# A change to a kernel

A Trainium2 kernel in raw Bass. Each change is traced through the code before it is run; then its result is given, and at the end why.

## The inputs

From the reference program:

~~~python
D_MODEL = 1024
BATCH = 1
SEQ = 1024
DEPTH = 1
DEC_BATCH = 8
DEC_SEQ = 1
PAST_LEN = 2048
PAGE_SIZE = 128
HEAD_DIM = 64
DIL_GROUPS = ((128, 1), (512, 4), (2048, 16))
N_GROUPS = 3
HEADS_PER_GROUP = 4
N_DIL_HEADS = N_GROUPS * HEADS_PER_GROUP
DIL_WIDTH = N_DIL_HEADS * HEAD_DIM
DIL_OUT = HEADS_PER_GROUP * HEAD_DIM
BLOCK = 128
POOL_WINDOWS = (2, 4, 8, 16)
POOL_GROUP = 128
POOL_WIDTH = POOL_GROUP * len(POOL_WINDOWS)
POOL_STATE = max(POOL_WINDOWS) - 1
MEM_LEN = 256
MEM_HEADS = 4
MEM_HEAD_DIM = 128
MEM_WIDTH = MEM_HEADS * MEM_HEAD_DIM
N_BUCKETS = 32
MAX_DISTANCE = 2048
D_FF = 2816
N_BRANCH = 3
IN_COLS = 3 * DIL_WIDTH + POOL_WIDTH + MEM_WIDTH + N_BRANCH * D_MODEL
EPS = 1e-6
NEG_INF = -1e30
kernel_name = "hybrid_dilated_pool_memory_decoder_step"
_drawn_inputs = setup_inputs
def setup_inputs(seed: int = 0) -> dict:
    key = jax.random.key(seed)
    ks = iter(jax.random.split(key, 40))
    f32 = jnp.float32
    def nrm(shape, scale):
        return jax.random.normal(next(ks), shape, f32) * scale
    def gain(shape):
        return 1.0 + nrm(shape, 0.1)
    D = D_MODEL
    inp = {}
    inp["x_prompt"] = nrm((BATCH, SEQ, D), 1.0)
    inp["x_sample"] = nrm((DEC_BATCH, DEC_SEQ, D), 1.0)
    for g, (win, dil) in enumerate(DIL_GROUPS):
        inp["cache_win%d_kv" % g] = nrm((DEPTH, DEC_BATCH, min(win, PAST_LEN), 2, HEADS_PER_GROUP, HEAD_DIM), 1.0)
    inp["state_pool"] = nrm((DEPTH, DEC_BATCH, POOL_STATE, POOL_WIDTH), 1.0)
    inp["cache_mem_kv"] = nrm((DEPTH, DEC_BATCH, MEM_LEN, 2, MEM_HEADS, MEM_HEAD_DIM), 1.0)
    inp["mem_prompt"] = nrm((BATCH, MEM_LEN, D), 1.0)
    inp["rel_bias"] = nrm((N_BUCKETS, N_DIL_HEADS), 0.5)
    inp["g_ffn1"] = gain((DEPTH, D))
    inp["w1_gate"] = nrm((DEPTH, D, D_FF), D ** -0.5)
    inp["w1_up"] = nrm((DEPTH, D, D_FF), D ** -0.5)
    inp["w1_down"] = nrm((DEPTH, D_FF, D), D_FF ** -0.5)
    inp["g_mix"] = gain((DEPTH, D))
    inp["w_in"] = nrm((DEPTH, D, IN_COLS), D ** -0.5)
    inp["w_pool"] = nrm((DEPTH, len(POOL_WINDOWS), POOL_GROUP, POOL_GROUP), POOL_GROUP ** -0.5)
    inp["pool_scale"] = gain((DEPTH, POOL_WIDTH))
    inp["g_mem"] = gain((DEPTH, D))
    inp["w_mem_kv"] = nrm((DEPTH, D, 2 * MEM_WIDTH), D ** -0.5)
    inp["w_oa"] = nrm((DEPTH, DIL_OUT, D), DIL_OUT ** -0.5)
    inp["w_ob"] = nrm((DEPTH, POOL_WIDTH, D), POOL_WIDTH ** -0.5)
    inp["w_oc"] = nrm((DEPTH, MEM_WIDTH, D), MEM_WIDTH ** -0.5)
    inp["w_out"] = nrm((DEPTH, D, D), D ** -0.5)
    inp["g_ffn2"] = gain((DEPTH, D))
    inp["w2_gate"] = nrm((DEPTH, D, D_FF), D ** -0.5)
    inp["w2_up"] = nrm((DEPTH, D, D_FF), D ** -0.5)
    inp["w2_down"] = nrm((DEPTH, D_FF, D), D_FF ** -0.5)
    inp["g_final"] = gain((D,))
    return inp
def setup_inputs(seed=0):
    import zlib
    import numpy as np
    out = dict(_drawn_inputs(seed))
    spreads = {}
    factors = {}
    for name, (base, spread) in spreads.items():
        noise = np.random.default_rng([zlib.crc32(name.encode()), seed]).standard_normal(out[name].shape)
        drawn = base * np.exp(spread * noise) if base else spread * noise
        out[name] = __import__('jax').numpy.asarray(drawn.astype(out[name].dtype))
    for name, factor in factors.items():
        out[name] = (out[name] * factor).astype(out[name].dtype)
    return out
~~~

## The kernel

This version passes the check below. Parts that the changes do not touch are left out, as marked.

~~~python
from contextlib import ExitStack
import math
import numpy as np
import concourse.bass as bass
from concourse import mybir
F32 = mybir.dt.float32
F32R = mybir.dt.float32r
ALU = mybir.AluOpType
ACT = mybir.ActivationFunctionType
AX_X = mybir.AxisListType.X
P = 128
D = 1024
SEQ = 1024
NS = 8
T = SEQ + NS
KD = D // P
CHUNKS = ((0, 352), (352, 352), (704, 328))
NCH = len(CHUNKS)
CH = CHUNKS[0][1]
TB = SEQ // P
F = 2816
EPS = 1e-6
G_FFN1, G_MIX, G_MEM, G_FFN2, G_FINAL = range(5)
GAIN_ROWS = 5 * KD
NPOOL = 4
class Count:
    def __init__(self, eng, sem, base=0):
        self.eng, self.sem, self.base, self.n = eng, sem, base, 0
    def then_wait(self, ins):
        self.n += 1
        ins.then_inc(self.sem, 1)
        self.eng.wait_ge(self.sem, self.base + self.n)
SEMS = []
def clear_semaphores(nc, keep=()):
    nc.clear_and_free_semaphores([sem for sem in SEMS if sem not in keep])
    SEMS[:] = keep
    nc.all_engine_barrier()
class Stage:
    def __init__(self, nc, name):
        self.nc, self.name, self.ctx = nc, name, ExitStack()
    def __enter__(self):
        return self
    def __exit__(self, *e):
        return self.ctx.__exit__(*e)
    def sbuf(self, name, shape, dt=F32):
        return self.ctx.enter_context(self.nc.sbuf_tensor(f"{self.name}_{name}", shape, dt))
    def sem(self, name):
# ... lines 48 to 55 stand in the diff
    return slice(0, CHUNKS[c][1])
class Stream:
    def __init__(self, nc, ctx):
        self.raw = ctx.enter_context(nc.sbuf_tensor("stream_raw", [P, KD, 2 * P], F32))
        self.high, self.low = ([ctx.enter_context(nc.sbuf_tensor(f"stream_{part}{t}", [P, KD, P], F32R))
                                for t in range(2)] for part in ("high", "low"))
        self.arrived = nc.alloc_semaphore("stream_arrived")
        self.rounded = nc.alloc_semaphore("stream_rounded")
        self.split = nc.alloc_semaphore("stream_split")
        self.base = 0
    def load(self, sp, n, w, col, i=None):
        if not isinstance(n, int) or n > 0:
            sp.wait_ge(self.split, 2 * n)
        first = col if i is None else col(i)
        sp.dma_start(self.raw[:, :, :], w[:, :, bass.ds(first, 2 * P)]).then_inc(self.arrived, 16)
    def load_all(self, sp, pairs, w, cols, then):
        with sp.Fori(1, pairs) as i:
            self.load(sp, self.base + i, w, cols, i)
        if then is not None:
            self.load(sp, self.base + pairs, *then)
    def split_high(self, act, n, t):
        act.wait_ge(self.arrived, 16 * (n + 1))
        act.activation(self.high[t][:, :, :], self.raw[:, :, t * P:(t + 1) * P], ACT.Copy).then_inc(self.rounded, 1)
    def split_low(self, dve, n, t):
        dve.wait_ge(self.rounded, n * 2 + (t + 1))
        dve.tensor_tensor(self.low[t][:, :, :], self.raw[:, :, t * P:(t + 1) * P], self.high[t][:, :, :].bitcast(F32),
                          ALU.subtract).then_inc(self.split, 1)
class Parts:
    def __init__(self, st, m, which):
        self.m, self.which = m, which
        self.high = st.sem("part_high")
        self.low = st.sem("part_low")
    def gain(self, k):
        return self.m.gain[:, self.which * KD + k:self.which * KD + k + 1]
    def scalar_high(self, act, k, c):
        act.activation(self.m.uh[:, k, chunk(c)], self.m.x[:, k, chunk(c)], ACT.Copy,
                       scale=self.gain(k)).then_inc(self.high, 1)
    def vector_low(self, dve, count, k, c):
        dve.wait_ge(self.high, count)
        dve.scalar_tensor_tensor(self.m.ul[:, k, chunk(c)], self.m.x[:, k, chunk(c)], self.gain(k),
                                 self.m.uh[:, k, chunk(c)].bitcast(F32), ALU.mult, ALU.subtract).then_inc(self.low, 1)
BIAS_BLOCK = 4
def load_tokens(nc, m, i, gains, first, early):
    with Stage(nc, "load") as st:
        tok = st.sbuf("tok", [P, TB + 1, D])
        junk = st.sbuf("junk", [P, 2, D])
        stat = st.sbuf("stat", [P, 3, TB + 1])
        diag = st.sbuf("diag", [P, 2, P])
        grow = st.sbuf("grow", [GAIN_ROWS + NPOOL, P])
        rel = st.sbuf("rel", [32, NG * HG])
        hot = st.sbuf("hot", [32, 2, NG, REACH + 1])
# ... lines 107 to 124 left out
        block = st.block()
# ... lines 126 to 288 left out
    def __init__(self, st, m, which, banks, sq=None, ssum=None):
# ... lines 290 to 341 left out
class Rights:
    SHAPE = (P, 2 * (len(ORDER) - 1), K2 * QW)
    def __init__(self, st, m, which, side="left"):
        self.m, self.which = m, which
        with m.nc.sbuf_tensor(f"{st.name}_rights_full", self.SHAPE, F32, side=side) as self.extra_full:
            pass
        self.space = ExitStack()
        self.extra = self.space.enter_context(m.nc.sbuf_tensor(f"{st.name}_rights", self.SHAPE, F32R, side=side))
# ... lines 350 to 460 left out
class Lefts:
    def __init__(self, st, m, w_gate, w_up, entry):
# ... lines 463 to 466 left out
        stream = [m.stream.high, m.stream.low]
# ... lines 468 to 473 left out
        self.base = m.raw_base
    def block(self, row, k_half):
        return self.m.stream.raw[:, k_half * K2:(k_half + 1) * K2, row * P:(row + 1) * P]
# ... lines 477 to 485 left out
    def arrived(self, engine, q):
        engine.wait_ge(self.m.raw_in, 16 * (self.base + q + 1))
# ... lines 488 to 513 left out
ROUNDS = (5, 3, 2, 1, 6, 7, 4)
# ... lines 515 to 594 left out
class Rounds:
    RING = 6
    STEPS = len(ROUNDS) * PAIRS
    GROUPS = 2 * HO
# ... lines 599 to 602 left out
    def __init__(self, st, m, pieces):
        self.m, self.pieces = m, pieces
        shape = [P, self.RING, WIDE]
        with m.nc.sbuf_tensor(f"{st.name}_left_raw", shape, F32) as self.left_raw:
# ... lines 607 to 610 left out
        with m.nc.sbuf_tensor(f"{st.name}_right_raw", shape, F32) as self.right_raw:
# ... lines 612 to 652 left out
        half, block = self.X_ORDER[n]
# ... lines 654 to 705 left out
        half, block = INTO[ROUNDS[r]]
# ... lines 707 to 714 left out
class Seam:
    BANKS = (3, 4, 5, 6)
    WHOLE = [(o, n, (0, 1)) for m_half, n in ((0, 0), (0, 1), (1, 1)) for o in range(m_half * HO, m_half * HO + HO)]
    FIRST = [(o, 0, (0,)) for o in range(HO, KD)]
# ... lines 719 to 737 left out
    def block(self, t, o, n, js):
        whole = t[:, o, :].rearrange("p (j n c) -> p j n c", j=2, n=2)
        return whole[:, js[0]:js[-1] + 1, n, :]
# ... lines 741 to 753 left out
        act.activation(self.block(self.m.uh, o, n, js), self.block(self.m.x, o, n, js), ACT.Copy, scale=self.gain(o)
                       ).then_inc(self.high, 1)
# ... lines 756 to 776 left out
    def tensor(self, pe, c):
        u, self.unit = self.unit, self.unit + 1
        before = len(self.WHOLE + self.FIRST)
        if u == 0:
            pe.wait_ge(self.low, before)
        if u == 1:
            pe.wait_ge(self.low, before + HO)
        if u == 1:
            pe.wait_ge(self.summed, before - 2)
# ... lines 786 to 826 left out
class Finish(Rounds):
# ... lines 828 to 939 left out
    def turn(self, pe, b, ks):
        before = self.GROUPS * (len(ROUNDS) - 1)
        for k in ks:
            late = k - HO + 1 if k >= HO else 0
            needed = before if b < 4 else before + HO if b < self.LATE else before + HO + late
# ... lines 945 to 1091 left out
def ffn(nc, m, name, which, w_gate, w_up, w_down, rest, next_norm, then, outputs=None, entry=None, block=None, early=None):
    with Stage(nc, name) as st:
# ... lines 1094 to 1118 left out
        stream = m.stream
# ... lines 1120 to 1127 left out
        def _(sp):
# ... lines 1129 to 1149 left out
            for q in range(SIDES):
# ... lines 1151 to 1157 left out
                elif then is not None:
                    sp.wait_ge(lefts.ready, ALL * SIDES)
                    stream.load(sp, stream.base, *then)
# ... lines 1161 to 1206 left out
        def _(act):
# ... lines 1208 to 1217 left out
            def after(q, j, n):
# ... lines 1219 to 1253 left out
            for q in range(SIDES):
                for j in range(2):
                    prepare = other_half if q == 0 and j == 0 else None
                    for n in range(ALL):
# ... lines 1258 to 1260 left out
                        after(q, j, n)
# ... lines 1262 to 1270 left out
            for s in range(2, down.STEPS):
                r, p = divmod(s, PAIRS)
                down.scalar(act, s)
                if then is not None and s in (6, 8):
                    act.wait_ge(product_done, done(SIDES - 1, 1, ALL - 1))
                    stream.split_high(act, stream.base, s // 2 - 3)
# ... lines 1277 to 1281 left out
        def _(dve):
# ... lines 1283 to 1286 left out
            def take(q, j, n):
# ... lines 1288 to 1337 left out
            for q in range(SIDES):
                for j in range(2):
                    prepare = other_half if q == 0 and j == 0 else None
                    for n in range(ALL):
                        if prepare and rest and n == 3:
                            dve.wait_ge(rest.norm.meaned, NCH)
                        take(q, j, n)
# ... lines 1345 to 1363 left out
            for s in range(3, down.STEPS):
                r, p = divmod(s, PAIRS)
                down.vector(dve, s)
                if then is not None and s in (6, 8):
                    stream.split_low(dve, stream.base, s // 2 - 3)
# ... lines 1369 to 1414 left out
GROUPS = ((128, 1), (512, 4), (2048, 16))
NG = len(GROUPS)
HG = 4
DH = 64
GW = HG * DH
QKV = NG * GW
NPOOL = 4
POOL_W = NPOOL * P
MH = 4
MEM = 256
MEM_W = MH * P
Z_COL = 3 * QKV
QM_COL = Z_COL + POOL_W
GATE_COL = QM_COL + MEM_W
NEG = -1e30
REACH = 128
RES = GW + 2 * HG
class Product:
    def __init__(self, st, m, w, cols, pairs, then, banks=2 * NCH):
        self.banks = banks
        self.m, self.w, self.cols, self.pairs, self.then = m, w, cols, pairs, then
        self.base = m.stream.base
        self.done = st.sem("product_done")
        self.taken = st.sem("product_taken")
    def load(self, sp):
        self.m.stream.load_all(sp, self.pairs, self.w, self.cols, self.then)
    def tensor_pair(self, pe, i, ready=None, after=None, rest=None, before=None):
        stream = self.m.stream
        for n in range(2 * NCH):
            t, c = divmod(n, NCH)
            if before is not None:
                before(n)
            if c == 0:
                pe.wait_ge(stream.split, (self.base + i) * 2 + (t + 1))
            if rest is not None:
                rest.tensor(pe, c)
            pe.wait_ge(self.taken, i * (2 * NCH) + (n + 1))
            for k in range(KD):
                if ready is not None and t == 0:
                    pe.wait_ge(ready[c], k + 1)
                last = product(pe, self.m.ps[:, n % self.banks, width(c)], stream.high[t][:, k, :], stream.low[t][:, k, :],
                               self.m.uh[:, k, chunk(c)], self.m.ul[:, k, chunk(c)], k == 0, k == KD - 1)
            last.then_inc(self.done, 1)
            if after is not None:
                after(n)
    def tensor(self, pe, rest=None):
        with pe.Fori(0, self.pairs) as i:
            self.tensor_pair(pe, i, rest=rest)
    def scalar_next(self, act, i, t):
        act.wait_ge(self.done, i * (2 * NCH) + (t + 1) * NCH)
        self.m.stream.split_high(act, self.base + i + 1, t)
    def scalar(self, act):
        with act.Fori(0, self.pairs) as i:
            for t in range(2):
# ... lines 1469 to 1482 stand in the diff
    def vector(self, dve, take, rest=None):
        self.vector_start(dve)
        if rest is not None:
            rest.vector(dve)
            rest.vector_inverts(dve, range(NCH))
        with dve.Fori(0, self.pairs) as i:
            self.vector_pair(dve, i, take)
    def tensor_with(self, pe, side, rest=None):
        for i in range(self.pairs):
            self.tensor_pair(pe, i, rest=rest, before=lambda n: side.tensor(pe, i * (2 * NCH) + n))
    def scalar_with(self, act, side):
        for i in range(self.pairs):
            for t in range(2):
                for c in range(NCH):
                    side.scalar(act, i * (2 * NCH) + t * NCH + c)
                self.scalar_next(act, i, t)
    def vector_with(self, dve, take, side):
        self.vector_start(dve)
        for i in range(self.pairs):
            self.vector_pair(dve, i, take, before=lambda n: side.vector(dve, i * (2 * NCH) + n))
    def tensor_beside(self, pe, beside, rest=None):
        for i in range(self.pairs):
            self.tensor_pair(pe, i, after=lambda n: beside(i * (2 * NCH) + n), rest=rest)
    def vector_beside(self, dve, take, beside):
        for i in range(self.pairs):
            self.vector_pair(dve, i, take, after=lambda n: beside(i * (2 * NCH) + n))
    def close(self):
        self.m.stream.base += self.pairs
def scaled(dve, m, c, out, src):
    return dve.tensor_tensor(out, src, m.rstd[:, chunk(c)], ALU.mult)
def blocks_of(g):
    in_residue = SEQ // GROUPS[g][1] // P
    return [(b, in_residue > 1 and b % in_residue != 0) for b in range(TB)]
class Space:
    def __init__(self, tensor, size):
        self.tensor, self.size, self.at = tensor, size, 0
    def tile(self, *shape):
        n = math.prod(shape)
        flat = self.tensor[:, self.at:self.at + n]
        self.at += n
        assert self.at <= self.size
        if len(shape) == 1:
            return flat
        if len(shape) == 2:
            return flat.rearrange("p (a b) -> p a b", a=shape[0])
        return flat.rearrange("p (a b c) -> p a b c", a=shape[0], b=shape[1])
FRONT_COLS = ([QM_COL + i * (2 * P) for i in range(MH // 2)] +
              [i * QKV + g * GW for g in range(NG) for i in range(3)] +
              [Z_COL + i * (2 * P) for i in range(NPOOL // 2)])
UNITS = 2 * NCH
PAIR_G = [MH // 2 + 3 * g for g in range(NG + 1)]
BESIDE_SIZE = 9220
OUTER_SIZE = KD * T
U_JOBS = UNITS * PAIR_G[0] + 1
U_GROUP = [UNITS * PAIR_G[g + 1] + 2 for g in range(NG)]
def front(nc, m, i, o, w_in, then, rest):
    with Stage(nc, "front") as st:
        beside = st.sbuf("beside", [P, BESIDE_SIZE])
        second, third = (Space(beside, BESIDE_SIZE) for _ in range(2))
        outer = Space(m.outer, OUTER_SIZE)
        q, kt, v = outer.tile(MH, T), outer.tile(MH, MEM), outer.tile(MEM // P, MEM_W)
        m.z = m.outer[:, 0:Z_SIZE].rearrange("p (k t) -> p k t", k=NPOOL)
        qkv_even = Space(m.x_flat, KD * T).tile(6, SEQ)
        qkv = [qkv_even, Space(m.outer, OUTER_SIZE).tile(6, SEQ), qkv_even]
        keys = MemoryKeys(st, m, kt, v)
        jobs = MemoryJobs(st, m, second, keys, q, kt, v, i["cache_mem_kv"])
        tiles = AttentionTiles(third)
        groups = []
        for g in range(NG):
            groups.append(Attention(st, m, g, qkv[g], tiles, o[f"new_win{g}_kv_prompt"], jobs,
                                    groups[-1] if groups else None))
        pairs = len(FRONT_COLS)
# ... lines 1555 to 1561 stand in the diff
            if i >= PAIR_G[NG]:
                k = (i - PAIR_G[NG]) * 2 + t
                return scaled(dve, m, c, m.z[:, k, PAD + CHUNKS[c][0]:PAD + CHUNKS[c][0] + CHUNKS[c][1]], src)
            g, part = divmod(i - PAIR_G[0], 3)
            return take_group(dve, m, g, part, t, c, qkv[g], src)
        def takes_start(dve, n):
            if n == UNITS * PAIR_G[0]:
                dve.wait_ge(keys.x_stored, 16)
            if n == UNITS * PAIR_G[1]:
                dve.wait_ge(jobs.prompt.stored, 16 * TB)
            if n == UNITS * PAIR_G[NG]:
                dve.memset(m.z[:, :, 0:PAD], 0.0)
        @block.sync
        def _(sp):
            for n in range(1, pairs):
                m.stream.load(sp, main.base + n, w_in, FRONT_COLS[n])
            m.stream.load(sp, main.base + pairs, *then)
        @block.tensor
        def _(pe):
            def sides(u):
                if u < U_JOBS:
                    keys.tensor(pe, u)
                if u >= U_JOBS:
                    jobs.tensor(pe, u - U_JOBS)
                for g in range(NG):
                    if u >= U_GROUP[g]:
                        groups[g].tensor(pe, u - U_GROUP[g])
            for n in range(pairs):
                main.tensor_pair(pe, n, rest=rest if n == 0 else None, before=lambda u: sides(n * UNITS + u))
        @block.scalar
        def _(act):
            rest.scalar(act)
            for n in range(pairs):
                for t in range(2):
                    for c in range(NCH):
                        u = n * UNITS + t * NCH + c
                        if u < U_JOBS:
                            keys.scalar(act, u)
                        if u >= U_JOBS:
                            jobs.scalar(act, u - U_JOBS)
# ... lines 1602 to 1608 stand in the diff
                if u >= U_JOBS:
                    jobs.vector(dve, u - U_JOBS)
                for g in range(NG):
                    if u >= U_GROUP[g]:
                        groups[g].vector(dve, u - U_GROUP[g])
                takes_start(dve, u)
            main.vector_start(dve)
            rest.vector(dve)
            def before(n, u):
                sides(n * UNITS + u)
# ... lines 1619 to 1625 stand in the diff
            jobs.gpsimd(gp, groups[0])
            for g in range(NG):
                groups[g].gpsimd(gp, groups[g + 1] if g + 1 < NG else None)
            for g in range(NG - 1):
                groups[g].stores_over(gp)
        main.close()
    return groups[NG - 1]
def take_group(dve, m, g, part, t, c, qkv, src):
    dil = GROUPS[g][1]
    n_l = (min(CHUNKS[c][0] + CHUNKS[c][1], SEQ) - CHUNKS[c][0]) // dil
    l0 = CHUNKS[c][0] // dil
    if c == NCH - 1:
        dve.tensor_tensor(m.s_qkv[:, part * (2 * NG) + (2 * g + t), :], src[:, SEQ - CHUNKS[c][0]:], m.rstd[:, SEQ:T],
                          ALU.mult)
    out = qkv[:, part * 2 + t, :].rearrange("p (r l) -> p r l", r=dil)[:, :, l0:l0 + n_l]
    by = m.rstd[:, CHUNKS[c][0]:CHUNKS[c][0] + n_l * dil]
    return dve.tensor_tensor(out, src[:, 0:n_l * dil].rearrange("p (l r) -> p r l", r=dil),
                             by.rearrange("p (l r) -> p r l", r=dil), ALU.mult)
class AttentionTiles:
    def __init__(self, space):
        self.kv = space.tile(Attention.RING, 2 * GW)
        self.bias = space.tile(HG, 2 * P)
        self.logit = space.tile(HG, 2 * P)
        self.prob = space.tile(HG, 2 * P)
        self.turned = space.tile(2, HG, P)
        self.neg = space.tile(HG)
        self.res = space.tile(Attention.RESULTS, RES)
        self.bias_raw = space.tile(HG, 2 * P)
class Attention:
    RING = 3
    RESULTS = 4
    def __init__(self, st, m, g, qkv, tiles, new_kv, jobs, prev):
        self.m, self.g, self.qkv, self.jobs, self.prev = m, g, qkv, jobs, prev
        self.dil = GROUPS[g][1]
        self.length = SEQ // self.dil
        self.blocks = blocks_of(g)
        self.pace = 2 if any(own for _, own in self.blocks) else 1
        self.parts = max(1, P // self.length)
        self.kv_bank = 7 if self.pace == 2 else 5
        self.kv_out = new_kv.rearrange("a n t c h d -> (a n t) (c h d)")
        self.kv, self.bias, self.logit, self.prob = tiles.kv, tiles.bias, tiles.logit, tiles.prob
        self.turned, self.neg, self.res, self.bias_raw = tiles.turned, tiles.neg, tiles.res, tiles.bias_raw
        self.bias_in = st.sem(f"g{g}_bias_in")
        self.bias_ready = st.sem(f"g{g}_bias_ready")
        self.kv_turned = st.sem(f"g{g}_kv_turned")
        self.kv_taken = st.sem(f"g{g}_kv_taken")
        self.scored = st.sem(f"g{g}_scored")
        self.logits = st.sem(f"g{g}_logits")
        self.maxed = st.sem(f"g{g}_maxed")
        self.negated = st.sem(f"g{g}_negated")
        self.exped = st.sem(f"g{g}_exped")
# ... lines 1677 to 1806 left out
    def stores_over(self, engine):
        for i in range(self.RING):
            self.kv_over(engine, i)
        for i in range(self.RESULTS):
            self.res_over(engine, i)
    def copy_keys(self, act, b):
# ... lines 1813 to 1815 left out
        before = b - self.RING
        if before >= 0:
            act.wait_ge(self.weighed, before + self.pace)
            if self.keeps[before]:
                act.wait_ge(self.kv_stored[b % self.RING],
                            16 * self.parts * sum(self.keeps[b % self.RING:before + 1:self.RING]))
# ... lines 1822 to 2099 left out
class SampleMemory:
# ... lines 2101 to 2103 left out
    ROUNDS, STRIP = 2, 32
# ... lines 2105 to 2290 left out
class Late:
    def __init__(self, st, m, high, low, sources):
# ... lines 2293 to 2296 left out
        self.before = [sum((SLOTS + 1) * kt for _, kt in BRANCHES[:j]) for j in range(len(BRANCHES))]
# ... lines 2298 to 2327 left out
    def vector(self, dve, j, q):
        kt = BRANCHES[j][1]
        for k in range(kt):
            dve.wait_ge(self.rounded, self.before[j] + q * kt + k + 1)
# ... lines 2332 to 2334 left out
    def ready(self, pe, j, c):
        q = next(q for q in range(SLOTS + 1) if self.columns(q).stop >= CHUNKS[c][0] + CHUNKS[c][1])
        pe.wait_ge(self.split, self.before[j] + (q + 1) * BRANCHES[j][1])
# ... lines 2338 to 2341 left out
def blend(nc, m, i, o, w_in, w_o, w_out, next_norm, then, attended, block):
    with Stage(nc, "blend") as st:
# ... lines 2344 to 2350 left out
        with nc.sbuf_tensor("blend_mix", [P, KD, T], F32, side="right") as mix:
            with nc.sbuf_tensor("blend_late_l", [P, most, T], F32R, side="right") as late_low:
                pass
        rights = Rights(st, m, next_norm, "right")
        pool = PoolCombine(st, m, Space(m.outer, OUTER_SIZE), i["state_pool"], i["w_pool"], o["new_pool_prompt"],
                           o["new_pool_sample"])
        samples = SampleAttention(st, nc, m, Space(m.outer, OUTER_SIZE), [i[f"cache_win{g}_kv"] for g in range(NG)],
                                  [o[f"new_win{g}_kv_sample"] for g in range(NG)], pool)
        late = Late(st, m, late_high, late_low, ((m.mem_out, m.s_mem, None, None),
                            (m.pool_out, m.s_pool, (pool.pool_stored, 16 * NPOOL), (pool.s_copied, 1)),
                            (m.att_out, m.s_att, (pool.att_stored, 16), (samples.att_taken, 4))))
        m.x = m.outer[:, :].rearrange("p (k t) -> p k t", k=KD)
        o_in = st.sem("o_in")
        o_high = st.sem("o_high")
        o_split = st.sem("o_split")
        gate_done = st.sem("gate_done")
        scaled_sem = st.sem("scaled")
        gated = st.sem("gated")
        o_done = st.sem("o_done")
        own = st.sem("own")
        mixed = st.sem("mixed")
        mix_high = st.sem("mix_high")
        mix_low = [st.sem(f"mix_low{c}") for c in range(NCH)]
        x_back = st.sem("x_back")
        out_in = [st.sem(f"out_in{t}") for t in range(2)]
        first_rows_in = st.sem("first_rows_in")
        lefts_rounded, lefts_ready = st.sem("lefts_rounded"), st.sem("lefts_ready")
        steps = len(BRANCHES) * BRANCH_STEPS
        pairs = steps // 2
        out_pairs = NCH * (KD // 2)
        out_units = NCH * KD
        proj = Product(st, m, w_out, None, out_pairs, then)
        proj.base += pairs
        norm = Norm(st, m, next_norm, (6, 7, 6), sq=gate[:, 0:2, :], ssum=spare)
        stream, base = m.stream, m.stream.base
        units = 2 * NCH
        def branch(s):
            return s // BRANCH_STEPS
        def sides(s, n):
            u = s * units + n
            jobs = []
            if U_POOL <= u < U_SAMPLE:
                jobs.append((pool, u - U_POOL))
            if u >= U_SAMPLE:
                jobs.append((samples, u - U_SAMPLE))
            return jobs
        def tile_of_x(n):
            return m.x[:, n % KD, chunk(n // KD)]
        @block.sync
        def _(sp):
            def load_o(p):
                j, n = divmod(p, BRANCH_STEPS // 2)
                if p:
                    sp.wait_ge(o_split, 2 * p)
                sp.dma_start(raw_o[:, 0:BRANCHES[j][1], :], w_o[BRANCHES[j][0]][:, :, n * 2 * P:(n + 1) * 2 * P]
                             ).then_inc(o_in, 16)
            load_o(0)
            late.load(sp, 0, o_done)
            for p in range(1, pairs):
                j, n = divmod(p, BRANCH_STEPS // 2)
                if n == 1 and j:
                    late.load(sp, j, o_done)
                stream.load(sp, base + p, w_in, GATE_COL + BRANCHES[j][0] * D + n * 2 * P)
                load_o(p)
            stream.load(sp, proj.base, w_out, 0)
            for n in range(2, out_units):
                o, t = n % KD, n % 2
                sp.wait_ge(stream.split, 2 * proj.base + n - 1)
                sp.dma_start(stream.raw[:, :, t * P:(t + 1) * P], w_out[:, :, o * P:(o + 1) * P]).then_inc(out_in[t], 16)
            for t, landed in enumerate((first_rows_in, m.raw_in)):
                sp.wait_ge(stream.split, 2 * proj.base + out_units - 1 + t)
                sp.dma_start(stream.raw[:, :, t * P:(t + 1) * P], then[:, :, t * P:(t + 1) * P]).then_inc(landed, 16)
        @block.tensor
        def _(pe):
            def gate_units(s):
                t = s % 2
                pe.wait_ge(stream.split, base * 2 + s + 1)
                for c in range(NCH):
                    pe.wait_ge(mixed, NCH * s + c + 1)
                    for k in range(KD):
                        last = product(pe, m.ps[:, c, width(c)], stream.high[t][:, k, :], stream.low[t][:, k, :],
                                       m.uh[:, k, chunk(c)], m.ul[:, k, chunk(c)], k == 0, k == KD - 1)
                    last.then_inc(gate_done, 1)
                    for job, u in sides(s, c):
                        job.tensor(pe, u)
            def branch_units(s):
                t, j = s % 2, branch(s)
                kt = BRANCHES[j][1]
                pe.wait_ge(o_split, s + 1)
                for c in range(NCH):
                    if s % BRANCH_STEPS == 0:
                        late.ready(pe, j, c)
                    pe.wait_ge(scaled_sem, NCH * s + c + 1)
                    for k in range(kt):
                        last = product(pe, m.ps[:, c, width(c)], o_h[t][:, k, :], o_l[t][:, k, :],
                                       late.high[:, k, chunk(c)], late.low[:, k, chunk(c)], k == 0, k == kt - 1)
                    last.then_inc(o_done, 1)
                    for job, u in sides(s, NCH + c):
                        job.tensor(pe, u)
            for s in range(steps):
                gate_units(s)
                branch_units(s)
            pe.wait_ge(samples.att_taken, 4)
            for n in range(out_units):
                c, t = n // KD, n % 2
                if n < NCH:
                    pe.wait_ge(mixed, NCH * steps + n + 1)
                pe.wait_ge(stream.split, 2 * proj.base + n + 1)
                pe.wait_ge(proj.taken, n + 1)
                for k in range(KD):
                    if n % KD == 0:
                        pe.wait_ge(mix_low[c], k + 1)
                    last = product(pe, m.ps[:, n % proj.banks, width(c)], stream.high[t][:, k, :], stream.low[t][:, k, :],
                                   m.uh[:, k, chunk(c)], m.ul[:, k, chunk(c)], k == 0, k == KD - 1)
                last.then_inc(proj.done, 1)
                if c and n % KD == MEAN_UNIT:
                    norm.tensor_mean(pe, c - 1, c * KD)
        @block.scalar
        def _(act):
            def high(s):
                t, j = s % 2, branch(s)
                kt = BRANCHES[j][1]
                act.wait_ge(o_in, (s // 2 + 1) * 16)
                if s >= 2:
                    act.wait_ge(o_done, NCH * (s - 1))
                act.activation(o_h[t][:, 0:kt, :], raw_o[:, 0:kt, t * P:(t + 1) * P], ACT.Copy).then_inc(o_high, 1)
            def mix_parts(c, ks):
                for k in ks:
                    act.wait_ge(mixed, NCH * (steps - KD + k + 1) + c + 1)
                    act.activation(m.uh[:, k, chunk(c)], mix[:, k, chunk(c)], ACT.Copy).then_inc(mix_high, 1)
            def step(s):
                j, first, last = branch(s), s % BRANCH_STEPS == 0, s == steps - 1
                for c in range(NCH):
                    if first and c < 2:
                        for q in ((0, 1), (2, 3, SLOTS))[c]:
                            late.scalar(act, j, q, o_done)
                    act.wait_ge(scaled_sem, NCH * s + c + 1)
                    act.activation(gate[:, c, width(c)], gate[:, c, width(c)], ACT.Sigmoid).then_inc(gated, 1)
                    for job, u in sides(s, c):
                        job.scalar(act, u)
                    if last and c < 2:
                        mix_parts(c, range(KD - 1))
                if last:
                    mix_parts(0, (KD - 1,))
                    mix_parts(1, (KD - 1,))
                stream.split_high(act, base + s // 2 + 1, s % 2)
                for c in range(NCH):
                    for job, u in sides(s, NCH + c):
# ... lines 2499 to 2504 stand in the diff
            for s in range(steps):
                step(s)
            act.wait_ge(o_done, NCH * steps)
            prepare = rights.scalar_steps(act, 0)
            for n in range(out_units):
                c = n // KD
                if n + 2 < out_units:
                    t = n % 2
                    act.wait_ge(proj.done, n + 1)
                    act.wait_ge(out_in[t], 16 * (n // 2 + 1))
                    act.activation(stream.high[t][:, :, :], stream.raw[:, :, t * P:(t + 1) * P], ACT.Copy
                                   ).then_inc(stream.rounded, 1)
                act.wait_ge(proj.taken, proj.banks + n + 1)
                norm.scalar_square(act, n, n % 2, tile_of_x(n), c)
                if n == out_units - 2:
                    act.wait_ge(proj.done, n + 1)
                    act.wait_ge(first_rows_in, 16)
                    for k_half in range(2):
                        ks = slice(k_half * K2, (k_half + 1) * K2)
                        act.activation(stream.high[0][:, ks, :], stream.raw[:, ks, 0:P], ACT.Copy
                                       ).then_inc(lefts_rounded, 1)
                if n < KD:
                    mix_parts(NCH - 1, (n,))
                if c == 1 and n % KD == MEAN_UNIT or n == out_units - 1:
                    norm.scalar_root(act, c - 1)
                if n == RIGHTS_UNITS[0]:
                    for part in mix_low:
                        act.wait_ge(part, KD)
                if n in RIGHTS_UNITS:
                    next(prepare)
        @block.vector
        def _(dve):
            order = Count(dve, own)
            def low(s):
                t, kt = s % 2, BRANCHES[branch(s)][1]
                dve.wait_ge(o_high, s + 1)
                dve.tensor_tensor(o_l[t][:, 0:kt, :], raw_o[:, 0:kt, t * P:(t + 1) * P], o_h[t][:, 0:kt, :].bitcast(F32),
                                  ALU.subtract).then_inc(o_split, 1)
            def mix_parts(c, ks, count):
                for n, k in enumerate(ks):
                    dve.wait_ge(mix_high, count + n + 1)
                    dve.tensor_tensor(m.ul[:, k, chunk(c)], mix[:, k, chunk(c)], m.uh[:, k, chunk(c)].bitcast(F32),
                                      ALU.subtract).then_inc(mix_low[c], 1)
            def scale(s, c):
                dve.wait_ge(gate_done, NCH * s + c + 1)
                dve.wait_ge(mixed, NCH * s + c + 1)
                scaled(dve, m, c, gate[:, c, width(c)], m.ps[:, c, width(c)]).then_inc(scaled_sem, 1)
            def blend_in(s, c):
                dve.wait_ge(o_done, NCH * s + c + 1)
                dve.wait_ge(gated, NCH * s + c + 1)
                g, proj_c, out = gate[:, c, width(c)], m.ps[:, c, width(c)], mix[:, s % KD, chunk(c)]
                if branch(s) == 0:
                    dve.tensor_tensor(out, g, proj_c, ALU.mult).then_inc(mixed, 1)
                else:
                    order.then_wait(dve.tensor_tensor(g, g, proj_c, ALU.mult))
                    dve.tensor_tensor(out, out, g, ALU.add).then_inc(mixed, 1)
            def step(s):
                j, first, last = branch(s), s % BRANCH_STEPS == 0, s == steps - 1
                for c in range(NCH):
                    if first and c < 2:
                        for q in ((0, 1), (2, 3, SLOTS))[c]:
                            late.vector(dve, j, q)
                    scale(s, c)
                    for job, u in sides(s, c):
                        job.vector(dve, u)
                    if last and c < 2:
                        mix_parts(c, range(KD - 1), c * (KD - 1))
                if s == 0:
                    attended.stores_over(dve)
                for c in range(NCH):
                    blend_in(s, c)
                    for job, u in sides(s, NCH + c):
                        job.vector(dve, u)
                if last:
                    mix_parts(0, (KD - 1,), 2 * (KD - 1))
                    mix_parts(1, (KD - 1,), 2 * (KD - 1) + 1)
                stream.split_low(dve, base + s // 2 + 1, s % 2)
                if s + 2 < steps:
# ... lines 2583 to 2588 stand in the diff
                step(s)
            dve.wait_ge(x_back, 16)
            prepare = rights.vector_steps(dve, 0)
            for n in range(out_units):
                c = n // KD
                x = tile_of_x(n)
                dve.wait_ge(proj.done, n + 1)
                dve.tensor_tensor(x, x, m.ps[:, n % proj.banks, width(c)], ALU.add).then_inc(proj.taken, 1)
                if n + 2 < out_units:
                    stream.split_low(dve, proj.base + n // 2 + 1, n % 2)
                if n == out_units - 2:
                    for k_half in range(2):
                        ks = slice(k_half * K2, (k_half + 1) * K2)
                        dve.wait_ge(lefts_rounded, k_half + 1)
                        dve.tensor_tensor(stream.low[0][:, ks, :], stream.raw[:, ks, 0:P],
                                          stream.high[0][:, ks, :].bitcast(F32), ALU.subtract).then_inc(lefts_ready, 1)
                if n < KD:
                    mix_parts(NCH - 1, (n,), 2 * KD + n)
                if c == 1 and n % KD == MEAN_UNIT or n == out_units - 1:
                    norm.vector_invert(dve, c - 1)
                if n in (RIGHTS_UNITS[0], RIGHTS_UNITS[HALF_KNOWN]):
                    dve.wait_ge(proj.taken, proj.banks + n + 1)
                if n in RIGHTS_UNITS:
                    next(prepare)
        @block.gpsimd
        def _(gp):
            pool.gpsimd(gp, attended)
            samples.gpsimd(gp)
            gp.dma_start(m.x, m.x_kept).then_inc(x_back, 16)
            gp.wait_ge(o_split, steps)
            norm.pool_clear(gp)
            for n in range(out_units):
                norm.add(gp, n, n % 2, n // KD)
        stream.base += pairs
        proj.close()
    return Rest(norm.parts, NCH, norm, NCH - 1), Entry(proj, out_units, rights, first_rows_in, lefts_rounded, lefts_ready)
class Entry:
    LEFTS_MADE = 2
    def __init__(self, proj, units, rights, first_rows_in, lefts_rounded, lefts_ready):
        self.proj, self.units, self.rights = proj, units, rights
        self.first_rows_in, self.lefts_rounded, self.lefts_ready = first_rows_in, lefts_rounded, lefts_ready
    def product_over(self, engine, n):
        engine.wait_ge(self.proj.done, n + 1)
    def banks_free(self, pe, banks):
        last = max(n for n in range(self.units) if n % self.proj.banks in banks)
        pe.wait_ge(self.proj.taken, self.proj.banks + last + 1)
POOL_WINDOWS = (2, 4, 8, 16)
HIST = 15
PAD = 16
Z_SIZE = NPOOL * (PAD + T)
SUM_SIZE = 2 * (PAD + SEQ)
PART_SIZE = TB * NG * RES
class PoolCombine:
# ... lines 2642 to 2646 left out
    def __init__(self, st, m, space, state_pool, w_pool, new_pool_prompt, new_pool_sample):
# ... lines 2648 to 2653 left out
        self.attended = arena[:, 0:2 * SEQ].rearrange("p (k t) -> p k t", k=2)
        self.whole = self.part[:, :, 0, 0:GW]
# ... lines 2656 to 2684 left out
        self.order = None
# ... lines 2686 to 2689 left out
    def gpsimd(self, gp, attended):
# ... lines 2691 to 2702 left out
        attended.stores_over(gp)
        gp.dma_start(self.part, self.m.group_out.rearrange("(b p) g c -> p b g c", p=P)).then_inc(self.part_in, 16)
        gp.wait_ge(self.att_copied, 4)
        gp.dma_start(self.m.att_out, self.attended).then_inc(self.att_stored, 16)
# ... lines 2707 to 2735 left out
    def scalar(self, act, u):
# ... lines 2737 to 2750 left out
        if u == self.U_TURN + 1:
            act.wait_ge(self.att_turned, 4)
            for n in range(4):
                k, half = divmod(n, 2)
                act.activation(self.attended[:, k, half * 512:(half + 1) * 512], m.ps[:, 3 + n, :],
                               ACT.Copy).then_inc(self.att_copied, 1)
    def finish_group(self, dve, k, src):
        z, order, window = self.z, self.order, POOL_WINDOWS[k]
# ... lines 2759 to 2805 left out
        order, top = self.order, self.top
# ... lines 2807 to 2813 left out
        order, part, fall, den = self.order, self.part, self.fall, self.den
# ... lines 2815 to 2823 left out
class SampleAttention:
# ... lines 2825 to 2829 left out
    ROUNDS, STRIP = 2, 32
# ... lines 2831 to 2875 left out
        self.order = None
# ... lines 2877 to 3037 left out
        m, order = self.m, self.order
# ... lines 3039 to 3051 left out
def decoder_step(nc, i, o):
# ... lines 3053 to 3055 left out
    with ExitStack() as ctx:
        def sb(name, shape, dt=F32):
            return ctx.enter_context(nc.sbuf_tensor(name, shape, dt))
        with nc.sbuf_tensor("uh_full", [P, KD, T], F32) as m.uh_full:
            pass
        m.uh = sb("uh", [P, KD, T], F32R)
        with nc.sbuf_tensor("ul_full", [P, KD, T], F32) as m.ul_full:
# ... lines 3063 to 3076 left out
        m.stream = Stream(nc, ctx)
        m.raw_in, m.raw_base = nc.alloc_semaphore("raw_in"), 0
        m.ps = ctx.enter_context(nc.psum_tensor("ps", [P, 8, 512], F32))
# ... lines 3080 to 3095 left out
        outer_space = ctx.enter_context(ExitStack())
        with nc.sbuf_tensor("x", [P, KD * T], F32) as m.x_flat:
# ... lines 3098 to 3103 left out
            m.outer = outer_space.enter_context(nc.sbuf_tensor("outer", [P, OUTER_SIZE], F32, side="right"))
            attended = front(nc, m, i, o, w_in, (w_in, GATE_COL + 2 * D), rest)
        clear_semaphores(nc, attended.kv_stored + attended.res_stored)
        with nc.Block() as block:
            rest, entry = blend(nc, m, i, o, w_in, w_o, w_out, G_FFN2, w_gate2[:, :, 0:2 * P], attended, block)
# ... lines 3109 to 3147 left out
~~~

## The check

Each version is built for the chip and then run in the instruction-level simulator with its race detector on. The run must end, and the outputs must be finite and agree with the reference within bounds. A version can fail by a data race, a semaphore race, a deadlock, NaN or inf, wrong values, a read of memory that it has not written, or a refusal by the build. The simulator fills memory that was never written with NaN and refuses most reads of bytes that still belong to an earlier tile.

## Change 1, to the kernel above

~~~diff
--- before.py
+++ after.py
@@ -48,8 +48,8 @@
         sem = self.nc.alloc_semaphore(f"{self.name}_{name}")
         SEMS.append(sem)
         return sem
-    def block(self):
-        return self.ctx.enter_context(self.nc.Block())
+    def block(self, drain_pool=True):
+        return self.ctx.enter_context(self.nc.Block(no_gpsimd_drain=not drain_pool))
 def chunk(c):
     return slice(CHUNKS[c][0], CHUNKS[c][0] + CHUNKS[c][1])
 def width(c):
@@ -1469,14 +1469,14 @@
                 self.scalar_next(act, i, t)
     def vector_start(self, dve):
         dve.sem_inc(self.taken, self.banks)
-    def vector_pair(self, dve, i, take, after=None, before=None, more=True):
+    def vector_pair(self, dve, i, take, after=None, before=None, splits=2):
         for n in range(2 * NCH):
             t, c = divmod(n, NCH)
             if before is not None:
                 before(n)
             dve.wait_ge(self.done, i * (2 * NCH) + (n + 1))
             take(dve, i, t, c, self.m.ps[:, n % self.banks, width(c)]).then_inc(self.taken, 1)
-            if c == NCH - 1 and more:
+            if c == NCH - 1 and t < splits:
                 self.m.stream.split_low(dve, self.base + i + 1, t)
             if after is not None:
                 after(n)
@@ -1555,7 +1555,7 @@
         main = Product(st, m, w_in, None, pairs, then, banks=NCH)
         keys.queries_taken = (main.taken, main.banks + UNITS * PAIR_G[0])
         rest.front_space(st)
-        block = st.block()
+        block = st.block(drain_pool=False)
         def take(dve, i, t, c, src):
             if i < PAIR_G[0]:
                 return scaled(dve, m, c, q[:, i * 2 + t, chunk(c)], src)
@@ -1602,7 +1602,8 @@
                         for g in range(NG):
                             if u >= U_GROUP[g]:
                                 groups[g].scalar(act, u - U_GROUP[g])
-                    main.scalar_next(act, n, t)
+                    if n < pairs - 1 or t == 0:
+                        main.scalar_next(act, n, t)
         @block.vector
         def _(dve):
             def sides(u):
@@ -1619,7 +1620,7 @@
                 if n == 0:
                     rest.vector_before(dve, u)
             for n in range(pairs):
-                main.vector_pair(dve, n, take, before=lambda u: before(n, u))
+                main.vector_pair(dve, n, take, before=lambda u: before(n, u), splits=2 if n < pairs - 1 else 1)
         @block.gpsimd
         def _(gp):
             keys.gpsimd(gp)
@@ -2499,6 +2500,7 @@
                         job.scalar(act, u)
                 if s + 2 < steps:
                     high(s + 2)
+            stream.split_high(act, base, 1)
             for t in range(2):
                 high(t)
             attended.stores_over(act)
@@ -2583,6 +2585,7 @@
                     low(s + 2)
             dve.sem_inc(mixed, NCH)
             proj.vector_start(dve)
+            stream.split_low(dve, base, 1)
             for t in range(2):
                 low(t)
             for s in range(steps):
~~~

### Trace

1. The hunks, in order.
 - `Stage.block` gains `drain_pool=True` and passes `no_gpsimd_drain=not drain_pool` to `nc.Block`.
 - `vector_pair` loses `more` and gains `splits=2`. The condition on `stream.split_low` becomes `c == NCH - 1 and t < splits`.
 - `front` calls `st.block(drain_pool=False)`, so the end of its block changes for the Pool engine.
 - The scalar loop of `front` calls `main.scalar_next(act, n, t)` only if `n < pairs - 1 or t == 0`. This touches `stream.high[1]`, `stream.raw` and `stream.rounded`.
 - The vector loop of `front` passes `splits=1` on the last pair. This touches `stream.low[1]` and `stream.split`.
 - `blend`, scalar: `stream.split_high(act, base, 1)` before the first `high(t)`.
 - `blend`, vector: `stream.split_low(dve, base, 1)` before the first `low(t)`.

2. What moves. `FRONT_COLS` has 2 + 9 + 2 = 13 entries, so `pairs` is 13. Call the stream base on entry to `front` B. On trip n=0 the scalar engine splits stream pair B+1, t=0 and 1. On n=6 it splits B+7, both halves. On n=12 it used to split B+13, both halves, and now it splits only t=0. On DVE, `splits=2` for n=0..11 admits t=0 and 1, and `splits=1` for n=12 admits t=0 only. The two engines drop the same half. `main.close()` adds 13, so `base` in `blend` is B+13. The calls `split_high(act, base, 1)` and `split_low(dve, base, 1)` restore exactly that half.

3. Do the counters keep their values across the stages? `stream.arrived`, `rounded` and `split` come from `nc.alloc_semaphore` directly, not from `Stage.sem`, so they never enter `SEMS` and `clear_semaphores` leaves them alone. At the end of `front`, `rounded` and `split` have reached 2(B+13)+1 = 2·base+1. In `blend` the first stream increment on ACT makes `rounded` 2·base+2. DVE waits `rounded >= n*2 + (t+1)` = 2·base+2, which is met by that one increment, and then raises `split` to 2·base+2. Only ACT raises `rounded` and only DVE raises `split`, so no other increment can stand in. The counts agree.

4. Does a reader in `front` still need the dropped half? PE in `front` waits `split >= (base+i)*2 + (t+1)`, at most 2(B+12)+2. That value comes from the splits on trip n=11, which keep both halves. The last SP load has index B+13 and waits `split >= 2*(B+13)`, the same value. Neither needs the half that moved.

5. Consumers in `blend`. `gate_units(0)` waits `split >= 2*base+1`, already true from `front`. `gate_units(1)` waits 2·base+2, now supplied by the new DVE line. SP's `stream.load(sp, base + 1, ...)` waits `split >= 2*(base+1)`, the same value, so `raw` cannot be overwritten before both halves are split. In `step(0)`, ACT calls `split_high(act, base+1, 0)` and DVE waits `rounded >= 2*base+3`; the new increment precedes it on the same engine. At a middle step s=10, the call is for `base+6`, t=0, with counts that follow in sequence. At the last step the call reaches pair `base + pairs` as before. The sequence is unchanged from there on.

6. Could the new waits form a cycle? ACT's first stream instruction waits `arrived >= 16*(base+1)`. SP issued that load inside `front`, and ACT already met the same wait there for t=0. Hence it passes at once. DVE runs `sem_inc(mixed, NCH)` and `vector_start` first, then waits only on ACT's new increment. ACT reaches that increment before any `o_in`, `scaled_sem` or `o_done` wait. SP's first load of `blend`, `load_o(0)`, has no wait (`if p:`). No cycle exists.

7. Is `high[1]` free when ACT writes it? The removed `scalar_next(12, 1)` carried `act.wait_ge(self.done, 78)`, which held the write until PE finished reading. In `blend` that wait is absent. DVE still executes `dve.wait_ge(self.done, 78)` for its last take, and it then ends the block. `clear_semaphores` follows with `nc.all_engine_barrier()`, so ACT begins `blend` after DVE passed that wait. The matmul itself carries `then_inc(self.done, 1)`; by the Trainium skill's page on PSUM, an engine-attached update fires on completion. `low[1]` is written by DVE itself after the same wait. The gap closes.

8. Are the source bytes and operands still valid? `raw` is allocated in `ctx`, outside both stages, so nothing of `blend` takes its slot. The load of pair `base` uses `(w_in, GATE_COL + 2 * D)`, and no SP load overwrites it until step 5's wait. Both operations are the same functions with the same dtypes and shapes as every other split. No space is added.

9. The missing Pool drain. Which Pool work can outlive the block of `front`? Printed: `groups[g].stores_over(gp)` for g=0 and 1 only, so stores of group 2 may be in flight. Their semaphores are kept: `clear_semaphores(nc, attended.kv_stored + attended.res_stored)`. Reuse of their sources is covered by `attended.stores_over` on ACT, DVE and Pool, before the `part` DMA reads `group_out`. The other stores shown are waited for: `keys.x_stored` and `jobs.prompt.stored` on DVE.

10. Is anything in `blend` written ahead of those waits? `high(t)` writes `o_h` before `attended.stores_over(act)`, `low(t)` writes `o_l`, and step 0 of DVE writes `gate` and late parts before its own. SP's `load_o(0)` writes `raw_o` with no such wait. The allocation lines of most of these tensors are left out, as is the body of `Attention.gpsimd`, so whether they share bytes with the `beside` tiles cannot be decided. The kept semaphores and the explicit waits show a layout designed for stores that are still in flight at this boundary. The new split lines themselves write only persistent stream tensors, so they need no such wait. Whether the drain formerly hid an overlap stays open as a residual risk.

11. Do callers still use `more`? The printed calls of `vector_pair` pass `after`, `before` or `splits` only. Left-out callers cannot be seen.

12. Weighing. The handover of half 1 is matched on both engines, in count and in data. The riskiest new access is ACT's write of `stream.high[1]` in `blend`; DVE's last `wait_ge(self.done, ...)` followed by the barrier closes it. The dropped Pool drain is the one remaining uncertainty, as a possible data race on stores of group 2, with the printed `stores_over` waits speaking against it. The forecast is a pass.

Verdict before the run: it passes the check (chance of passing: 80 in 100).

### Result

The version failed with a data race.

~~~text
RaceCondition: Single-core race (core 0)
WRITE(blend_late_l) without proper synchronization with prior op READ(front_beside) that updates front_g2_kv_stored0 to 80, but this WRITE only waited on front_g2_kv_stored0 >= 64. Both are SDMA packets (numbered per (queue, engine) ring, over the whole run, in the order their producers registered them): prior is packets on SWDGE queue 0 (qPoolDynamic) engines 0,1,2,3,4,5,6,7,8,9,10,11,12,13,14,15 (#96 on engine 0); current is packets on HWDGE queue of SP (qSPDynamicHW) engines 0,1,2,3,4,5,6,7,8,9,10,11,12,13,14,15 (#302 on engine 0): different DMA queues, and nothing but a waited semaphore or [cut]
Prior Instruction I-15555 :  PL DMACopy wait:S[front_g2_kv_taken]>=7 out=[dt.float32@out_new_win2_kv_prompt_set+6144:[[8192, 64], [1, 512]]] in=[dt.float32@front_beside_set:[[9220, 64], [1, 512]]] queue=qPoolDynamic mode=Copy oob_is_err=True cce_op=AluOpType.bypass single_packet=False ant_dge_precooked=False  update:S[front_g2_kv_stored0]+=16
Current Instruction I-15619 :  SP DMACopy out=[dt.float32@blend_late_l_set:[[4128, 128], [1032, 4], [1, 256]]] in=[dt.float32@mem_out_set:[[1024, 512], [1, 1], [1, 256]]] queue=qSPDynamicHW mode=Copy oob_is_err=True cce_op=AluOpType.bypass single_packet=False ant_dge_precooked=False  update:S[blend_late_in0]+=16
~~~

## Trying a fix

SP's load into `blend_late_l`, from `late.load(sp, 0, o_done)`, overwrites `front_beside` bytes that a Pool store of group 2 still reads. Group 2 has `dil` 16, so `length` is 64 and `parts` 2: each kept block adds 32. Slot 0 of `RING` holds blocks 0, 3 and 6. Before block 6, `copy_keys` waits for 64; the barrier passes that on to SP. The named store, behind `front_g2_kv_taken` >= 7, is block 6's first part and gives 80; its second gives 96. `drain_pool=False` removed the drain at the block's end. Step 9 counted waits on ACT, DVE and Pool, but SP has none. SP needs `attended.stores_over(sp)`. Before `load_o(0)`, it also orders `raw_o`, then `high` through `o_in` and `low` through `o_high`. The message is cut after "semaphore or".

~~~diff
--- before.py
+++ after.py
@@ -2406,4 +2406,5 @@
                 sp.dma_start(raw_o[:, 0:BRANCHES[j][1], :], w_o[BRANCHES[j][0]][:, :, n * 2 * P:(n + 1) * 2 * P]
                              ).then_inc(o_in, 16)
+            attended.stores_over(sp)
             load_o(0)
             late.load(sp, 0, o_done)
~~~

SP now waits for every key/value and result store of group 2 before its first write in `blend`. ACT's `high`, DVE's `low` and DVE's later `gate` writes follow through `o_in` and `o_high`. The semaphores are kept across the clear, and Pool issued the stores before the barrier, so no cycle arises. No count or space changes. A left-out Pool access ahead of its own `stores_over` could still hide a second race; a pass is likely. Chance of passing: 85 in 100.

The patched version passed the check.

The pass confirms that SP's missing wait was the fault, and the patch cures it; the patched version was not run on a chip. It orders more than the message asks: `load_o(0)` now waits too, and that `raw_o` needed it is a guess at left-out allocations. The message gives 64 and 80; that the 64 comes from `copy_keys` and that 96 is the full count rest on `keeps`, which is left out. That `stores_over` waits for every store of group 2 rests on the bodies of `kv_over` and `res_over`, also left out. The dropped drain and the moved half-split stay.

## Why change 1 failed

The rule is that DMAs on different queues have no order of their own: the Trainium skill's DMA page lets only the full completion increment show that a transfer is over, and the engine that issues the overwriting DMA has to be ordered after that. Before the change, the drain at the end of `front`'s block likely supplied this order for SP. A chip could store overwritten bytes to the output (not run).

The trace in hindsight. Step 9 named the right stores and the right missing drain, then accepted `stores_over` on ACT, DVE and Pool as cover without asking which engine first writes the freed bytes. Step 10 did reach SP, but stopped at `load_o(0)` and `raw_o`; it did not examine the next line, `late.load(sp, 0, o_done)`, and it took the waits elsewhere as signs of a design that allows for stores in flight. A list of the engines that write SBUF in `blend`, or issue DMAs into it, against the `stores_over` calls shows SP without one. `beside` is freed when `Stage("front")` exits, so a new tile on its bytes had to be presumed. Step 12 then wrongly counted the printed `stores_over` waits against a race and called ACT's write of `stream.high[1]` the riskiest access. Steps 3, 5 and 7 hold: the moved half-split is matched in counts and data, and the patched version keeps it.

To carry over. When a block's end-of-stage Pool drain is removed, list every DMA store that can still be reading the stage's tiles, then check that each engine's first write, or first issued DMA, that may land in those bytes is ordered after that store's full count; a wait on another engine covers it only if something then orders it after that wait.
